# A change to a kernel

A Trainium2 kernel in Tile. Each change is traced through the code before it is run; then its result is given, and at the end why.

## The reference

~~~python
import math
import jax, jax.numpy as jnp
from jax import lax
import numpy as np
D_MODEL = 1024
BATCH = 1
SEQ = 1024
DEPTH = 2
CHUNK = 64
N_A_LAYERS = DEPTH // 2
N_B_LAYERS = DEPTH - N_A_LAYERS
RET_HEADS = 8
RET_QK_DIM = D_MODEL // RET_HEADS
RET_V_DIM = 2 * RET_QK_DIM
RET_QK_WIDTH = RET_HEADS * RET_QK_DIM
RET_WIDTH = RET_HEADS * RET_V_DIM
RET_IN_WIDTH = 2 * RET_QK_WIDTH + 2 * RET_WIDTH
DIFF_HEADS = 8
DIFF_HEAD_DIM = D_MODEL // (2 * DIFF_HEADS)
DIFF_V_DIM = 2 * DIFF_HEAD_DIM
DIFF_QK_WIDTH = DIFF_HEADS * 2 * DIFF_HEAD_DIM
DIFF_WIDTH = DIFF_HEADS * DIFF_V_DIM
DIFF_IN_WIDTH = DIFF_QK_WIDTH + DIFF_WIDTH
KV_WIDTH = DIFF_QK_WIDTH + DIFF_WIDTH
ROPE_THETA = 10000.0
Q_BLOCK = 128
EPS = 1e-6
kernel_name = "yoco_retention_diffattn_sandwich"
def rmsnorm(x, g):
    xf = x.astype(jnp.float32)
    y = xf * lax.rsqrt(jnp.mean(xf * xf, axis=-1, keepdims=True) + EPS)
    return (y * g.astype(jnp.float32)).astype(x.dtype)
def rope(x):
    s, dim = x.shape[1], x.shape[-1]
    half = dim // 2
    inv = ROPE_THETA ** (-jnp.arange(half, dtype=jnp.float32) / half)
    ang = jnp.arange(s, dtype=jnp.float32)[:, None] * inv[None, :]
    shape = (1, s) + (1,) * (x.ndim - 3) + (half,)
    cos = jnp.cos(ang).reshape(shape)
    sin = jnp.sin(ang).reshape(shape)
    xf = x.astype(jnp.float32)
    x1, x2 = xf[..., :half], xf[..., half:]
    return jnp.concatenate([x1 * cos - x2 * sin, x1 * sin + x2 * cos], axis=-1).astype(x.dtype)
def retention(q, k, v):
    b, s, h, dk = q.shape
    dv = v.shape[-1]
    n = s // CHUNK
    log_gamma = jnp.log1p(-jnp.exp2(-5.0 - jnp.arange(h, dtype=jnp.float32)))
    pos = jnp.arange(CHUNK, dtype=jnp.float32)
    diff = pos[:, None] - pos[None, :]
    decay_mask = jnp.where(diff[None] >= 0,
                           jnp.exp(jnp.maximum(diff, 0.0)[None] * log_gamma[:, None, None]),
                           0.0)
    q_decay = jnp.exp((pos[None, :] + 1.0) * log_gamma[:, None])[:, :, None]
    k_decay = jnp.exp((CHUNK - 1.0 - pos[None, :]) * log_gamma[:, None])[:, :, None]
    chunk_decay = jnp.exp(CHUNK * log_gamma)[None, :, None, None]
    def to_chunks(t):
        return t.astype(jnp.float32).reshape(b, n, CHUNK, h, t.shape[-1]).transpose(1, 0, 3, 2, 4)
    qc = to_chunks(q)
    kc = to_chunks(k) * (dk ** -0.5)
    vc = to_chunks(v)
    scores = jnp.einsum('nbhid,nbhjd->nbhij', qc, kc) * decay_mask[None, None]
    intra = jnp.einsum('nbhij,nbhje->nbhie', scores, vc)
    def step(state, inp):
        q_i, k_i, v_i = inp
        inter = jnp.einsum('bhcd,bhde->bhce', q_i * q_decay, state)
        state = state * chunk_decay + jnp.einsum('bhcd,bhce->bhde', k_i * k_decay, v_i)
        return state, inter
    state0 = jnp.zeros((b, h, dk, dv), jnp.float32)
    _, inter = lax.scan(step, state0, (qc, kc, vc))
    o = (intra + inter).transpose(1, 0, 3, 2, 4).reshape(b, s, h, dv)
    mu = jnp.mean(o, axis=-1, keepdims=True)
    var = jnp.mean(jnp.square(o - mu), axis=-1, keepdims=True)
    return (o - mu) * lax.rsqrt(var + EPS)
def diff_attention(q, k, v, lam):
    b, s, h, _, dh = q.shape
    dv = v.shape[-1]
    nblk = s // Q_BLOCK
    scale = dh ** -0.5
    qb = q.reshape(b, nblk, Q_BLOCK, h, 2, dh).transpose(1, 0, 2, 3, 4, 5)
    kf = k.astype(jnp.float32)
    vf = v.astype(jnp.float32)
    key_chunk = jnp.arange(s) // CHUNK
    neg = jnp.finfo(jnp.float32).min
    def block(args):
        q_i, i = args
        q_chunk = (i * Q_BLOCK + jnp.arange(Q_BLOCK)) // CHUNK
        mask = key_chunk[None, :] <= q_chunk[:, None]
        sc = jnp.einsum('bqhtd,bkhtd->bhtqk', q_i.astype(jnp.float32), kf) * scale
        p = jax.nn.softmax(jnp.where(mask, sc, neg), axis=-1)
        w = p[:, :, 0] - lam * p[:, :, 1]
        return jnp.einsum('bhqk,bkhe->bqhe', w, vf)
    out = lax.map(block, (qb, jnp.arange(nblk)))
    return out.transpose(1, 0, 2, 3, 4).reshape(b, s, h, dv)
def setup_inputs(seed: int = 0) -> dict:
    key = jax.random.key(seed)
    ks = jax.random.split(key, 16)
    f32 = jnp.float32
    def nrm(k, shape, scale):
        return jax.random.normal(k, shape, f32) * scale
    return {
        "x": nrm(ks[0], (BATCH, SEQ, D_MODEL), 1.0),
        "pre_norm": 1.0 + nrm(ks[1], (DEPTH, D_MODEL), 0.02),
        "post_norm": 1.0 + nrm(ks[2], (DEPTH, D_MODEL), 0.02),
        "w_in_a": nrm(ks[3], (N_A_LAYERS, D_MODEL, RET_IN_WIDTH), D_MODEL ** -0.5),
        "w_out_a": nrm(ks[4], (N_A_LAYERS, RET_WIDTH, D_MODEL), RET_WIDTH ** -0.5),
        "kv_norm": 1.0 + nrm(ks[5], (D_MODEL,), 0.02),
        "w_kv": nrm(ks[6], (D_MODEL, KV_WIDTH), D_MODEL ** -0.5),
        "w_in_b": nrm(ks[7], (N_B_LAYERS, D_MODEL, DIFF_IN_WIDTH), D_MODEL ** -0.5),
        "lam_q1": nrm(ks[8], (N_B_LAYERS, DIFF_HEAD_DIM), 0.1),
        "lam_k1": nrm(ks[9], (N_B_LAYERS, DIFF_HEAD_DIM), 0.1),
        "lam_q2": nrm(ks[10], (N_B_LAYERS, DIFF_HEAD_DIM), 0.1),
        "lam_k2": nrm(ks[11], (N_B_LAYERS, DIFF_HEAD_DIM), 0.1),
        "sub_norm_b": 1.0 + nrm(ks[12], (N_B_LAYERS, DIFF_V_DIM), 0.02),
        "w_out_b": nrm(ks[13], (N_B_LAYERS, DIFF_WIDTH, D_MODEL), DIFF_WIDTH ** -0.5),
    }
def reference(x, pre_norm, post_norm, w_in_a, w_out_a, kv_norm, w_kv, w_in_b,
              lam_q1, lam_k1, lam_q2, lam_k2, sub_norm_b, w_out_b):
    b, s, _ = x.shape
    k_shared = None
    v_shared = None
    for layer in range(DEPTH):
        h = rmsnorm(x, pre_norm[layer])
        if layer < N_A_LAYERS:
            proj = h @ w_in_a[layer]
            q = proj[..., :RET_QK_WIDTH].reshape(b, s, RET_HEADS, RET_QK_DIM)
            k = proj[..., RET_QK_WIDTH:2 * RET_QK_WIDTH].reshape(b, s, RET_HEADS, RET_QK_DIM)
            v = proj[..., 2 * RET_QK_WIDTH:2 * RET_QK_WIDTH + RET_WIDTH].reshape(b, s, RET_HEADS, RET_V_DIM)
            gate = proj[..., 2 * RET_QK_WIDTH + RET_WIDTH:]
            o = retention(rope(q), rope(k), v).reshape(b, s, RET_WIDTH)
            y = (o.astype(x.dtype) * jax.nn.silu(gate)) @ w_out_a[layer]
        else:
            j = layer - N_A_LAYERS
            if k_shared is None:
                kv = rmsnorm(x, kv_norm) @ w_kv
                k_shared = rope(kv[..., :DIFF_QK_WIDTH].reshape(b, s, DIFF_HEADS, 2, DIFF_HEAD_DIM))
                v_shared = kv[..., DIFF_QK_WIDTH:].reshape(b, s, DIFF_HEADS, DIFF_V_DIM)
            lambda_init = 0.8 - 0.6 * math.exp(-0.3 * layer)
            lam = (jnp.exp(jnp.sum(lam_q1[j].astype(jnp.float32) * lam_k1[j].astype(jnp.float32)))
                   - jnp.exp(jnp.sum(lam_q2[j].astype(jnp.float32) * lam_k2[j].astype(jnp.float32)))
                   + lambda_init)
            proj = h @ w_in_b[layer - N_A_LAYERS]
            q = rope(proj[..., :DIFF_QK_WIDTH].reshape(b, s, DIFF_HEADS, 2, DIFF_HEAD_DIM))
            gate = proj[..., DIFF_QK_WIDTH:]
            o = diff_attention(q, k_shared, v_shared, lam)
            o = rmsnorm(o, sub_norm_b[j]) * (1.0 - lambda_init)
            o = o.reshape(b, s, DIFF_WIDTH).astype(x.dtype)
            y = (o * jax.nn.silu(gate)) @ w_out_b[j]
        x = x + rmsnorm(y, post_norm[layer])
    return x
_drawn_inputs = setup_inputs
def setup_inputs(seed=0):
    import zlib
    import numpy as np
    out = dict(_drawn_inputs(seed))
    spreads = {}
    factors = {'kv_norm': 3.019, 'lam_k1': 8.0, 'lam_q2': 8.0, 'sub_norm_b': 5.363}
    for name, (base, spread) in spreads.items():
        noise = np.random.default_rng([zlib.crc32(name.encode()), seed]).standard_normal(out[name].shape)
        drawn = base * np.exp(spread * noise) if base else spread * noise
        out[name] = __import__('jax').numpy.asarray(drawn.astype(out[name].dtype))
    for name, factor in factors.items():
        out[name] = (out[name] * factor).astype(out[name].dtype)
    return out
~~~

## The kernel

This version passes the check below. Parts that the changes do not touch are left out, as marked.

~~~python
# ... lines 1 to 6 stand in the diff
from concourse import mybir
from concourse._compat import with_exitstack
from concourse.masks import make_identity
F32 = mybir.dt.float32
F32R = mybir.dt.float32r
AF = mybir.ActivationFunctionType
ALU = mybir.AluOpType
AX = mybir.AxisListType
P = 128
D = 1024
S = 1024
NC = S // P
NS = D // P
H = 8
# ... lines 21 to 24 left out
def f32(ap):
    return ap.bitcast(F32)
@with_exitstack
def yoco_kernel(ctx: ExitStack, tc: tile.TileContext, a: dict):
    nc = tc.nc
    const = ctx.enter_context(tc.tile_pool(name="const", bufs=1))
    sb = ctx.enter_context(tc.tile_pool(name="sb", bufs=1))
    dram = ctx.enter_context(tc.tile_pool(name="dram", bufs=1, space=bass.MemoryType.DRAM))
    psum = ctx.enter_context(tc.tile_pool(name="psum", bufs=1, space=bass.MemoryType.PSUM))
    ogd = dram.tile([S, 2 * D], F32, name="ogd")
    y0d = dram.tile([S, D], F32, name="y0d")
    x2d = dram.tile([S, D], F32, name="x2d")
    og2d = dram.tile([S, D], F32, name="og2d")
    qd = dram.tile([H, 4, 64, S], F32, name="qd")
    kd = dram.tile([H, 2, 2, 64, S], F32, name="kd")
# ... lines 40 to 46 stand in the diff
        return sbuf("x", shape, dt, nm)
    def wt(shape, nm, dt=F32R):
        return sbuf("w", shape, dt, nm)
    def wta(shape, nm, dt=F32R):
        return sbuf("wa", shape, dt, nm)
    def st_(shape, nm):
        return sbuf("st", shape, F32, nm)
    def kt(shape, nm, dt=F32):
        return sbuf("k", shape, dt, nm)
    def sm(n):
        return sbuf("m", [P, n], F32, "m")
    PB = {"g": 2, "s2": 2, "s": 2}
    def ps(tag, n=512):
        return psum.tile([P, n], F32, name=f"p{tag}_{next(uid)}", tag=tag, bufs=PB[tag])
    gains = const.tile([P, 25], F32, name="gains")
    g_pre0, g_pre1, g_kv, g_sub = gains[:, 0:8], gains[:, 8:16], gains[:, 16:24], gains[:, 24:25]
    ident = const.tile([P, P], F32, name="ident")
    mhalf = const.tile([P, 4], F32, name="mhalf")
    rstd = const.tile([P, NC], F32, name="rstd")
    avec = const.tile([P, NC, H], F32, name="avec")
    svec = const.tile([P, NC, H], F32, name="svec")
    s2vec = const.tile([P, NC, H], F32, name="s2vec")
    dvs = const.tile([P, 2, H], F32, name="dvs")
    mask = const.tile([P, P], F32, name="mask")
    def split(hi, lo, src, scale=None):
        if scale is None:
            nc.scalar.activation(hi, src, AF.Copy)
            nc.vector.tensor_tensor(out=lo, in0=src, in1=f32(hi), op=ALU.subtract)
        else:
            nc.scalar.activation(hi, src, AF.Copy, scale=scale)
            nc.vector.scalar_tensor_tensor(
                out=lo, in0=src, scalar=scale, in1=f32(hi), op0=ALU.mult, op1=ALU.subtract
            )
    def mm3(out, ops, first=True, last=True):
        n = 3 * len(ops)
        i = 0
        for lh, ll, rh, rl in ops:
            for l, r in ((lh, rh), (lh, rl), (ll, rh)):
                nc.tensor.matmul(out, l, r, start=(first and i == 0), stop=(last and i == n - 1))
                i += 1
    def rsqrt(out, in_, mul, add, n=1):
# ... lines 88 to 94 left out
    def load_x(c, parts=1):
        th, o = c // 4, (c % 4) * P
        n = NS // parts
        st = st_([P, NS, P], "stx")
        for i in range(parts):
            sl = slice(i * n, (i + 1) * n)
            nc.sync.dma_start(st[:, sl], a["xT"][c, :, sl])
            split(xT[th][0][:, sl, o : o + P], xT[th][1][:, sl, o : o + P], st[:, sl])
    def stats_x(c):
        xr = st_([P, D], "xr")
        nc.sync.dma_start(xr, a["x"][c * P : (c + 1) * P, :])
        junk = kt([P, D], "junk")
        ssq = sm(1)
        nc.scalar.activation(junk, xr, AF.Square, accum_out=ssq)
        r = rstd[:, c : c + 1]
        rsqrt(r, ssq, 1.0 / D, EPS)
        nc.vector.tensor_scalar(out=avec[:, c, :], in0=dvs[:, 0, :], scalar1=r, scalar2=r, op0=ALU.mult, op1=ALU.mult)
        nc.vector.tensor_scalar(out=svec[:, c, :], in0=dvs[:, 1, :], scalar1=r, scalar2=None, op0=ALU.mult)
        nc.vector.tensor_tensor(out=s2vec[:, c, :], in0=svec[:, c, :], in1=svec[:, c, :], op=ALU.mult)
    def load_qkv(h, s, tiles):
        w = wt([P, 2, 512], f"wq{h}{s}")
        tiles.append(w)
        st = st_([P, 512], "stw")
        nc.sync.dma_start(st, a["wa"][h, s, :, 0:512])
        split(w[:, 0, :], w[:, 1, :], st, g_pre0[:, s : s + 1])
    def load_gate(h, s, tiles):
        w = wta([P, 2, 2, 256], f"wg{h}{s}")
        st = st_([P, 2, 256], "stg")
        nc.sync.dma_start(st, a["wa"][h, s : s + 2, :, 512:768].rearrange("s p c -> p s c"))
        for i in range(2):
            split(w[:, i, 0], w[:, i, 1], st[:, i], g_pre0[:, s + i : s + i + 1])
            tiles.append(w[:, i])
    def load_wa(h):
        wq, wg = [], []
        for s in range(NS):
            load_qkv(h, s, wq)
            if s % 2 == 1:
                load_gate(h, s - 1, wg)
        return wq, wg
    nc.sync.dma_start(gains, a["gains"])
    load_x(0, parts=2)
    wq, wg = [], []
    load_qkv(0, 0, wq)
    load_qkv(0, 1, wq)
    load_x(1)
    for s in range(2, NS):
        load_qkv(0, s, wq)
    make_identity(nc, ident)
    nc.vector.memset(mhalf, -0.5)
    nc.sync.dma_start(dvs, a["dvs"])
    nc.sync.dma_start(cosA, a["cosA"])
    nc.sync.dma_start(ssinA, a["ssinA"])
    stats_x(0)
    for s in range(0, NS, 2):
        load_gate(0, s, wg)
    nc.sync.dma_start(mask, a["mask"])
    load_x(2)
    stats_x(1)
    w_next = (wq, wg)
    def xs(c, s):
        th, o = c // 4, (c % 4) * P
        return xT[th][0][:, s, o : o + P], xT[th][1][:, s, o : o + P]
    def gemm_qkv(pqs, wq, slabs):
        for s in slabs:
            for c, pq in pqs:
                mm3(pq, [(*xs(c, s), wq[s][:, 0, :], wq[s][:, 1, :])], s == 0, s == NS - 1)
# ... lines 161 to 168 stand in the diff
        u["us"] = r1[:, 512:1024].rearrange("p (a d) -> p a d", a=2)
        u["kk"], u["qq"], u["ss"] = (r2[:, i * 256 : i * 256 + 256].rearrange("p (a d) -> p a d", a=2) for i in range(3))
        q4 = pq[:, 0:256].rearrange("p (f e d) -> p f e d", f=2, e=2)
        o4 = lambda t: t.rearrange("p (e f d) -> p f e d", e=2, f=2)
        cb = cosA[:, c, :].unsqueeze(1).unsqueeze(1).to_broadcast([P, 2, 2, 64])
        snb = ssinA[:, c].unsqueeze(2).to_broadcast([P, 2, 2, 64])
        nc.vector.tensor_tensor(out=o4(t1), in0=q4, in1=cb, op=ALU.mult)
        nc.vector.tensor_tensor(out=o4(t2), in0=q4[:, ::-1], in1=snb, op=ALU.mult)
        nc.gpsimd.tensor_tensor(out=qk, in0=t1, in1=t2, op=ALU.add)
        split(u["v"][:, 0, :], u["v"][:, 1, :], pq[:, 256:512], avec[:, c, u["h"] : u["h"] + 1])
    def gate_and_transpose(u):
        c, qk, qkT = u["c"], u["qk"], u["qkT"]
        pgt = u["pp"][:, 0:256]
        mm3(pgt, [(*xs(c, s), u["wg"][s][:, 0, :], u["wg"][s][:, 1, :]) for s in range(NS)])
        pt = ps("s", 256)
        nc.tensor.transpose(pt[:, 0:P], qk[:, 0:P], ident)
        nc.tensor.transpose(pt[:, P:256], qk[:, P:256], ident)
        nc.scalar.activation(qkT, pt, AF.Copy)
        nc.scalar.activation(u["og"], pgt, AF.Silu, scale=rstd[:, c : c + 1])
        if c < NC - 1:
            kk = u["kk"]
            nc.scalar.activation(kk[:, 0, :], qk[:, P:256], AF.Copy)
# ... lines 191 to 203 left out
    def combine(u):
        h, c = u["h"], u["c"]
        v, us, kk, qq, ss, og = (u[x] for x in ("v", "us", "kk", "qq", "ss", "og"))
# ... lines 207 to 209 left out
        ops = [(ss[:, 0, :], ss[:, 1, :], v[:, 0, :], v[:, 1, :])]
# ... lines 211 to 217 left out
        if c < NC - 1:
            mm3(pk, [(kk[:, 0, :], kk[:, 1, :], v[:, 0, :], v[:, 1, :])])
            Un = sbuf("u", [P, 256], F32, "U")
            if c == 0:
                nc.vector.tensor_copy(Un, pk)
            else:
                nc.vector.scalar_tensor_tensor(out=Un, in0=U, scalar=g128, in1=pk, op0=ALU.mult, op1=ALU.add)
            state["U"] = Un
        st6, mv, r = sm(6), sm(2), sm(1)
        nc.vector.bn_stats(st6, pU)
        nc.vector.bn_aggr(mv, st6)
        rsqrt(r, mv[:, 1:2], s2vec[:, c, h : h + 1], EPS)
        nc.vector.scalar_tensor_tensor(out=og, in0=pU, scalar=mv[:, 0:1], in1=og, op0=ALU.subtract, op1=ALU.mult)
        nc.vector.tensor_scalar(
            out=og, in0=og, scalar1=r, scalar2=svec[:, c, h : h + 1], op0=ALU.mult, op1=ALU.mult
        )
        nc.sync.dma_start(ogd[c * P : (c + 1) * P, h * DV : (h + 1) * DV], og)
    prev = None
    early = [ps("g"), ps("g")]
    gemm_qkv(list(enumerate(early)), w_next[0], range(NS))
    for i in range(H * NC):
        h, c = divmod(i, NC)
        if c == 0:
            wq, wg = w_next
        u = {"h": h, "c": c, "wg": wg, "pp": ps("s2", 1024)}
        u["pq"] = early[i] if i < 2 else ps("g")
        if i >= 2:
            gemm_qkv([(c, u["pq"])], wq, range(0, NS // 2))
        if prev:
            score(prev)
        if i >= 2:
            gemm_qkv([(c, u["pq"])], wq, range(NS // 2, NS))
        rotate(u)
        if prev:
            combine(prev)
        gate_and_transpose(u)
        prev = u
        if h == 0 and c + 2 < NC:
            if c + 3 < NC:
                load_x(c + 3)
            stats_x(c + 2)
        if c == (1 if h else 5) and h + 1 < H:
            w_next = load_wa(h + 1)
    score(prev)
    combine(prev)
    def load_wo(src, f, gain, hi, lo):
        st = st_([P, D], "sto")
        nc.sync.dma_start(st, src[f * P : (f + 1) * P, :])
        split(hi, lo, st, gain)
        return hi, lo
    def transposed(dst_h, dst_l, src):
        for q in range(2):
            pt = ps("s2", 512)
            for j in range(4):
                f = q * 4 + j
                nc.tensor.transpose(pt[:, j * P : (j + 1) * P], src[:, f * P : (f + 1) * P], ident)
            pv = pt.rearrange("p (j q) -> p j q", j=4)
            split(dst_h[:, q * 4 : q * 4 + 4, :], dst_l[:, q * 4 : q * 4 + 4, :], pv)
    def run(steps, lags):
        for i in range(NC + max(lags)):
# ... lines 278 to 284 stand in the diff
    wo0 += [load_wo(a["woa"], f, None, wta([P, D], "woh"), wta([P, D], "wol")) for f in range(4, 8)]
    wo1 = []
    x2T = []
    T = {}
# ... lines 289 to 295 stand in the diff
        og, oh, ol = T.pop(t)
        y = kt([P, D], "y")
        for hf in range(2):
            py = ps("g")
            cs = slice(hf * 512, hf * 512 + 512)
            mm3(py, [(oh[:, f, :], ol[:, f, :], wo0[f][0][:, cs], wo0[f][1][:, cs]) for f in range(8)])
# ... lines 302 to 308 stand in the diff
        og, oh, ol = T[t]
        y = kt([P, D], "y")
        nc.sync.dma_start(y, y0d[ts_, :])
        xr = st_([P, D], "xr")
        nc.sync.dma_start(xr, a["x"][ts_, :])
        for hf in range(2):
            py = ps("g")
            cs = slice(hf * 512, hf * 512 + 512)
            mm3(py, [(oh[:, f, :], ol[:, f, :], wo1[f][0][:, cs], wo1[f][1][:, cs]) for f in range(8)])
            nc.vector.tensor_tensor(out=y[:, cs], in0=py, in1=y[:, cs], op=ALU.add)
        ssq, r = sm(1), sm(1)
        nc.scalar.activation(og, y, AF.Square, accum_out=ssq)
        rsqrt(r, ssq, 1.0 / D, EPS)
        nc.vector.scalar_tensor_tensor(out=y, in0=y, scalar=r, in1=gp0, op0=ALU.mult, op1=ALU.mult)
        nc.vector.tensor_tensor(out=xr, in0=y, in1=xr, op=ALU.add)
        nc.sync.dma_start(x2d[ts_, :], xr)
        ssq2, r2 = sm(1), sm(1)
        nc.scalar.activation(og, xr, AF.Square, accum_out=ssq2)
        rsqrt(r2, ssq2, 1.0 / D, EPS)
        nc.scalar.activation(y, xr, AF.Copy, scale=r2)
        T[t] = y
    def fin1(t):
        th, o = t // 4, (t % 4) * P
        if t % 4 == 0:
            x2T.append([xt([P, NS, 512], f"x2T{th}{hl}") for hl in range(2)])
        transposed(x2T[th][0][:, :, o : o + P], x2T[th][1][:, :, o : o + P], T.pop(t))
    run([lambda t: prep(0, t), gemm0], [0, 1])
    run([lambda t: prep(1, t), gemm1, fin1], [0, 1, 2])
    tabB = const.tile([P, 2 * S], F32, name="tabB", tag="tab")
# ... lines 338 to 415 stand in the diff
        lam = st_([P, 256], "lam")
        nc.sync.dma_start(lam, a["lam"].to_broadcast([P, 256]))
        le = sm(2)
        lp = st_([P, 2, 64], "lp")
        lv = lam.rearrange("p (a b d) -> p a b d", a=2, b=2)
        nc.vector.tensor_tensor(out=lp, in0=lv[:, :, 0, :], in1=lv[:, :, 1, :], op=ALU.mult)
        nc.vector.tensor_reduce(out=le, in_=lp, axis=AX.X, op=ALU.add)
        nc.scalar.activation(le, le, AF.Exp)
# ... lines 424 to 430 stand in the diff
        nt = 512 * (th + 1)
        q = wta([P, 2, 512], "q")
        nc.sync.dma_start(f32(q), qd[h, :, :, tk].rearrange("(t s) d k -> (s d) t k", t=2))
        if th == 0:
            kh = wta([P, 2, 512], "kh")
            kht = [kh[:, 0], kh[:, 1]]
            src = kd[h, 0, :, :, 0:nt].rearrange("t d k -> d t k")
            nc.sync.dma_start(f32(kh)[0:64], src)
            nc.sync.dma_start(f32(kh)[64:128], src)
            kv = wta([P, 2, 512], "kv")
            kl, v = kv[:, 0], f32(kv)[:, 1].rearrange("p (c e) -> p c e", c=4)
        else:
            kht = [wta([P, S], "kh"), wta([P, S], "kh")]
            for t in range(2):
                nc.sync.dma_start(f32(kht[t])[0:64], kd[h, 0, t])
                nc.sync.dma_start(f32(kht[t])[64:128], kd[h, 0, t])
            kl = wta([P, S], "kl")
# ... lines 448 to 465 stand in the diff
            cs = slice(c0, min(nk, c0 + 512))
            nc.tensor.matmul(sc[:, cs], q[:, t, qs], kht[t][:, cs], start=True, stop=False)
            nc.tensor.matmul(sc[:, cs], q[rows, t, qs], kl[rows, cs], start=False, stop=True)
        nc.vector.memset(sc[0:64, nk - 64 : nk], NEG)
        nc.vector.tensor_reduce(out=nm[:, t : t + 1], in_=sc[:, :nk], axis=AX.X, op=ALU.max, negate=True)
        pr = u["P"][t][:, :nk]
        nc.scalar.activation(pr, sc[:, :nk], AF.Exp, bias=nm[:, t : t + 1], accum_out=s_[:, t : t + 1])
        if t == 1:
            rc, cf, w = u["rc"], u["cf"], u["P"][0][:, :nk]
            nc.vector.reciprocal(rc, s_)
            nc.vector.tensor_scalar(
                out=cf, in0=s_[:, 0:1], scalar1=rc[:, 1:2], scalar2=nlam, op0=ALU.mult, op1=ALU.mult
# ... lines 478 to 485 stand in the diff
        pt = ps("s")
        for k in range(k0, k1, P):
# ... lines 488 to 518 stand in the diff
        heads = {}
        def fetch(k):
            if k < len(blocks) and blocks[k][:2] not in heads:
                h, th = blocks[k][:2]
                if (th, h // 2) not in projected:
                    return False
                heads[h, th] = load_head(h, th)
            return True
        for k in range(len(blocks) + 2):
            while not fetch(k):
                yield None
            fetch(k + 2)
            c_ = None
            if k < len(blocks):
                h, th, j = blocks[k]
                c_ = {"n": k, "h": h, "th": th, "j": j, "nk": (th * 4 + j + 1) * P, "hd": heads[h, th]}
            if c_:
                scores(c_, 0)
                yield 0.11 * (c_["nk"] // P)
            if a_:
                values(a_)
                yield 0.22 * (a_["nk"] // P)
            if c_:
                scores(c_, 1)
                yield 0.11 * (c_["nk"] // P)
            if b_:
                turn(b_, 0)
                yield 0.44
                if b_["nk"] > 512:
                    turn(b_, 1)
# ... lines 549 to 574 stand in the diff
                f = q * 4 + j
                nc.tensor.transpose(pt[:, j * P : (j + 1) * P], og[:, f * P : (f + 1) * P], ident)
            pv = pt.rearrange("p (j q) -> p j q", j=4)
            split(oh[:, q * 4 : q * 4 + 4, :], ol[:, q * 4 : q * 4 + 4, :], pv)
        T[t] = oh, ol
    def out_gemm(t):
        ts_ = slice(t * P, (t + 1) * P)
        oh, ol = T.pop(t)
        y = kt([P, D], "y")
        xr = st_([P, D], "xr")
        nc.sync.dma_start(xr, x2d[ts_, :])
        sq2, sq, r = sm(2), sm(1), sm(1)
        junk = kt([P, 512], "junk")
        for hf in range(2):
            cs = slice(hf * 512, hf * 512 + 512)
            py = ps("g")
            for f in range(8):
                mm3(py, [(oh[:, f, :], ol[:, f, :], wob[f][0][:, cs], wob[f][1][:, cs])], f == 0, f == 7)
# ... lines 593 to 599 stand in the diff
        rsqrt(r, sq, 1.0 / D, EPS)
        for hf in range(2):
            cs = slice(hf * 512, hf * 512 + 512)
# ... lines 603 to 643 stand in the diff
    tok = np.arange(S, dtype=f)
    def table(half):
        inv = np.power(f(10000.0), -np.arange(half, dtype=f) / f(half))
        ang = tok[:, None] * inv[None, :]
        return np.cos(ang), np.sin(ang)
    c, s = table(64)
    cosA = np.ascontiguousarray(c.reshape(NC, P, 64).transpose(1, 0, 2))
    s = s.reshape(NC, P, 64).transpose(1, 0, 2)
    ssinA = np.ascontiguousarray(np.stack([-s, s], axis=2))
    c, s = table(32)
    cosB = np.ascontiguousarray(np.tile(c.T, (4, 1)))
    sinB = np.ascontiguousarray(np.tile(s.T, (4, 1)))
    lg = np.log1p(-np.exp2(-5.0 - np.arange(H)))
# ... lines 657 to 659 left out
    return {
        "cosA": cosA.astype(f),
        "ssinA": ssinA.astype(f),
        "cosB": cosB.astype(f),
        "sinB": sinB.astype(f),
# ... lines 665 to 667 left out
def _layout(i):
# ... lines 669 to 676 left out
    wa = np.concatenate([qk.reshape(D, H, 256), v, g], axis=2)
    wa = wa.reshape(NS, P, H, 768).transpose(2, 0, 1, 3)
# ... lines 679 to 683 left out
    wb = np.stack([np.concatenate([rot(m[:, :1024]), m[:, 1024:].reshape(D, 4, 256)], axis=2) for m in (wi, wkv)])
    wb = wb.reshape(2, NS, P, 4, 512).transpose(0, 3, 1, 2, 4)
# ... lines 686 to 715 left out
~~~

## The check

Each version is built for the chip and then run in the instruction-level simulator with its race detector on. The run must end, and the outputs must be finite and agree with the reference within bounds. A version can fail by a data race, a semaphore race, a deadlock, NaN or inf, wrong values, a read of memory that it has not written, or a refusal by the build. The simulator fills memory that was never written with NaN and refuses most reads of bytes that still belong to an earlier tile. Tile gives a tile its slot at its first write; tiles of one tag take their slots in the order in which the code first writes them, while other ready work may be reordered; a deadlock over slots is found when the kernel is built. The race detector takes semaphore waits and drains, with what follows from them, as order. Queue order serves between TensorE's matmuls and transposes, except in the row-tile case below; on another engine it does not order a compute instruction's write after an earlier compute instruction's read, whatever the distance. It also counts as data races, when nothing orders them, two engines on one PSUM bank and 32-partition quadrant, reads included; two matmuls from different row tiles of one tiling mode into one bank and quadrant; and two Pool instructions in which different Q7 cores both read or both write the same 16 partitions, the cores being counted from each operand's start partition. A wait on an engine's compute instruction covers its earlier compute instructions. Most reads of SBUF or PSUM bytes last written under another tensor's name are refused, padding included.

## Change 1, to the kernel above

~~~diff
--- before.py
+++ after.py
@@ -1,6 +1,5 @@
 import math
 from contextlib import ExitStack
-from itertools import islice
 import numpy as np
 import concourse.bass as bass
 import concourse.tile as tile
@@ -40,7 +39,7 @@
     vd = dram.tile([S, D], F32, name="vd")
     gd = dram.tile([S, D], F32, name="gd")
     uid = iter(range(1 << 30))
-    BUFS = {"x": 4, "w": 12, "wa": 8, "st": 5, "k": 6, "m": 48, "u": 2}
+    BUFS = {"x": 4, "w": 10, "wa": 8, "st": 4, "k": 4, "p0": 2, "p1": 1, "wT": 2, "ob": 2, "m": 48, "u": 2}
     def sbuf(tag, shape, dt, nm):
         return sb.tile(shape, dt, name=f"{nm}_{next(uid)}", tag=tag, bufs=BUFS[tag])
     def xt(shape, nm, dt=F32R):
@@ -161,8 +160,8 @@
     def rotate(u):
         c = u["c"]
         pq, pp, wg = u["pq"], u["pp"], u["wg"]
-        a1 = kt([P, 1024], "a1")
-        r1, r2 = kt([P, 1024], "r1", F32R), kt([P, 768], "r2", F32R)
+        a1 = sbuf("p0", [P, 1024], F32, "a1")
+        r1, r2 = sbuf("wT", [P, 1024], F32R, "r1"), kt([P, 768], "r2", F32R)
         t1, t2, qk, og = (a1[:, i * 256 : i * 256 + 256] for i in range(4))
         u.update(qk=qk, qkT=t1, sc=t2[:, 0:P], og=og)
         u["v"] = r1[:, 0:512].rearrange("p (a d) -> p a d", a=2)
@@ -278,7 +277,7 @@
             for f, lag in zip(steps, lags):
                 if 0 <= i - lag < NC:
                     f(i - lag)
-    gp0 = const.tile([P, D], F32, name="gp0", tag="gp")
+    gp0 = sbuf("p1", [P, D], F32, "gp0")
     nc.sync.dma_start(gp0, a["post"][0:1, :].to_broadcast([P, D]))
     xw = [xt([P, 4, D], f"xw{hl}") for hl in range(2)]
     wo0 = [load_wo(a["woa"], f, None, xw[0][:, f, :], xw[1][:, f, :]) for f in range(4)]
@@ -289,7 +288,7 @@
     def prep(grp, t):
         og = st_([P, D], "og")
         nc.sync.dma_start(og, ogd[t * P : (t + 1) * P, grp * D : (grp + 1) * D])
-        oh, ol = kt([P, NS, P], "oh", F32R), kt([P, NS, P], "ol", F32R)
+        oh, ol = sbuf("p0", [P, NS, P], F32R, "oh"), sbuf("wT", [P, NS, P], F32R, "ol")
         transposed(oh, ol, og)
         T[t] = [og, oh, ol]
     def gemm0(t):
@@ -302,7 +301,7 @@
             nc.scalar.activation(y[:, cs], py, AF.Copy)
         nc.sync.dma_start(y0d[t * P : (t + 1) * P, :], y)
         f = 8 + t
-        wtag = wt if t < 6 else wta
+        wtag = wt if t < 5 else wta
         wo1.append(load_wo(a["woa"], f, None, wtag([P, D], "woh"), wtag([P, D], "wol")))
     def gemm1(t):
         ts_ = slice(t * P, (t + 1) * P)
@@ -338,78 +337,72 @@
     cosB, sinB = tabB[:, 0:S], tabB[:, S:]
     nc.sync.dma_start(cosB, a["cosB"])
     nc.sync.dma_start(sinB, a["sinB"])
-    gp = const.tile([P, D], F32, name="gp1", tag="gp")
+    def project(X, p, ths, late=None):
+        gain = g_pre1 if X == 0 else g_kv
+        wb = []
+        for s in range(NS):
+            st = st_([P, 512], "stb")
+            nc.sync.dma_start(st, a["wb"][X, p, s])
+            w = wt([P, 2, 512], f"wb{X}{p}{s}")
+            split(w[:, 0, :], w[:, 1, :], st, gain[:, s : s + 1])
+            wb.append(w)
+        if late:
+            late()
+        for th in ths:
+            tk = slice(th * 512, th * 512 + 512)
+            xh, xl = x2T[th]
+            pab = []
+            for half in range(2):
+                cs = slice(half * P, half * P + P)
+                pp = ps("g")
+                for s in range(NS):
+                    mm3(pp, [(wb[s][:, 0, cs], wb[s][:, 1, cs], xh[:, s, :], xl[:, s, :])], s == 0, s == NS - 1)
+                    if s < NS - 1:
+                        yield 0.65
+                pab.append(pp)
+                if half == 0:
+                    yield 0.65
+            pA, pB = pab
+            scale = 0.125 if X == 0 else 1.0
+            ta, tb = kt([P, 2, 512], "ta"), kt([P, 2, 512], "tb")
+            for dst, src, tab in ((ta[:, 0], pA, cosB), (tb[:, 0], pA, sinB), (ta[:, 1], pB, sinB), (tb[:, 1], pB, cosB)):
+                nc.vector.scalar_tensor_tensor(
+                    out=dst, in0=src, scalar=scale, in1=tab[:, tk], op0=ALU.mult, op1=ALU.mult
+                )
+            nc.gpsimd.tensor_tensor(out=ta[:, 0], in0=ta[:, 0], in1=ta[:, 1], op=ALU.subtract)
+            nc.gpsimd.tensor_tensor(out=tb[:, 0], in0=tb[:, 0], in1=tb[:, 1], op=ALU.add)
+            for half, yy in enumerate((ta[:, 0], tb[:, 0])):
+                yhl = kt([P, 2, 512], "yhl", F32R)
+                split(yhl[:, 0], yhl[:, 1], yy)
+                r0 = half * 32
+                for hl in range(2):
+                    for t in range(2):
+                        rows = f32(yhl)[t * 64 : t * 64 + 64, hl, :]
+                        if X == 0:
+                            slot = 2 * t + (hl if t == 0 else 1 - hl)
+                            dst = qd[2 * p : 2 * p + 2, slot, r0 : r0 + 32, tk]
+                        else:
+                            dst = kd[2 * p : 2 * p + 2, hl, t, r0 : r0 + 32, tk]
+                        nc.sync.dma_start(dst, rows)
+            yield 0.65
+            vg = st_([P, 4, 256], "vg")
+            for j in range(4):
+                js = slice(j * P, j * P + P)
+                pv = ps("g", 256)
+                for s in range(0, NS, 2):
+                    ops = [(xh[:, i, js], xl[:, i, js], wb[i][:, 0, 256:], wb[i][:, 1, 256:]) for i in (s, s + 1)]
+                    mm3(pv, ops, s == 0, s == NS - 2)
+                    if s < NS - 2:
+                        yield 0.65
+                nc.scalar.activation(vg[:, j], pv, AF.Copy)
+                if j < 3:
+                    yield 0.65
+            dst = (gd if X == 0 else vd)[tk, p * 256 : p * 256 + 256].rearrange("(j q) e -> q j e", j=4)
+            nc.sync.dma_start(dst, vg)
+            if X == 1:
+                projected.add((th, p))
+            yield 0.65
     projected = set()
-    def project(th):
-        tk = slice(th * 512, th * 512 + 512)
-        xh, xl = x2T[th]
-        for p in range(4):
-            for X in range(2):
-                gain = g_pre1 if X == 0 else g_kv
-                wb = []
-                for s in range(NS):
-                    st = st_([P, 512], "stb")
-                    nc.sync.dma_start(st, a["wb"][X, p, s])
-                    w = wt([P, 2, 512], f"wb{X}{p}{s}")
-                    split(w[:, 0, :], w[:, 1, :], st, gain[:, s : s + 1])
-                    wb.append(w)
-                pab = []
-                for half in range(2):
-                    cs = slice(half * P, half * P + P)
-                    pp = ps("g")
-                    for s in range(NS):
-                        mm3(pp, [(wb[s][:, 0, cs], wb[s][:, 1, cs], xh[:, s, :], xl[:, s, :])], s == 0, s == NS - 1)
-                        if s < NS - 1:
-                            yield 0.65
-                    pab.append(pp)
-                    if half == 0:
-                        yield 0.65
-                pA, pB = pab
-                scale = 0.125 if X == 0 else 1.0
-                ta, tb = kt([P, 2, 512], "ta"), kt([P, 2, 512], "tb")
-                for dst, src, tab in ((ta[:, 0], pA, cosB), (tb[:, 0], pA, sinB), (ta[:, 1], pB, sinB), (tb[:, 1], pB, cosB)):
-                    nc.vector.scalar_tensor_tensor(
-                        out=dst, in0=src, scalar=scale, in1=tab[:, tk], op0=ALU.mult, op1=ALU.mult
-                    )
-                nc.gpsimd.tensor_tensor(out=ta[:, 0], in0=ta[:, 0], in1=ta[:, 1], op=ALU.subtract)
-                nc.gpsimd.tensor_tensor(out=tb[:, 0], in0=tb[:, 0], in1=tb[:, 1], op=ALU.add)
-                for half, yy in enumerate((ta[:, 0], tb[:, 0])):
-                    yhl = kt([P, 2, 512], "yhl", F32R)
-                    split(yhl[:, 0], yhl[:, 1], yy)
-                    r0 = half * 32
-                    for hl in range(2):
-                        for t in range(2):
-                            rows = f32(yhl)[t * 64 : t * 64 + 64, hl, :]
-                            if X == 0:
-                                slot = 2 * t + (hl if t == 0 else 1 - hl)
-                                dst = qd[2 * p : 2 * p + 2, slot, r0 : r0 + 32, tk]
-                            else:
-                                dst = kd[2 * p : 2 * p + 2, hl, t, r0 : r0 + 32, tk]
-                            nc.sync.dma_start(dst, rows)
-                yield 0.65
-                vg = kt([P, 4, 256], "vg")
-                for j in range(4):
-                    c = th * 4 + j
-                    js = slice(j * P, j * P + P)
-                    pv = ps("g", 256)
-                    for s in range(0, NS, 2):
-                        ops = [(xh[:, i, js], xl[:, i, js], wb[i][:, 0, 256:], wb[i][:, 1, 256:]) for i in (s, s + 1)]
-                        mm3(pv, ops, s == 0, s == NS - 2)
-                        if s < NS - 2:
-                            yield 0.65
-                    if X == 1:
-                        nc.vector.tensor_copy(vg[:, j], pv)
-                    elif th == 0:
-                        nc.scalar.activation(vg[:, j], pv, AF.Silu)
-                    else:
-                        nc.scalar.activation(vg[:, j], pv, AF.Copy)
-                    if j < 3:
-                        yield 0.65
-                dst = (gd if X == 0 else vd)[tk, p * 256 : p * 256 + 256].rearrange("(j q) e -> q j e", j=4)
-                nc.sync.dma_start(dst, vg)
-                if X == 1:
-                    projected.add((th, p))
-                yield 0.65
     nlam = const.tile([P, 1], F32, name="nlam")
     gsub = const.tile([P, 1], F32, name="gsub")
     def lambdas():
@@ -424,7 +417,6 @@
         nc.vector.tensor_tensor(out=nlam, in0=le[:, 1:2], in1=le[:, 0:1], op=ALU.subtract)
         nc.vector.tensor_scalar(out=nlam, in0=nlam, scalar1=-LAM_INIT, scalar2=None, op0=ALU.add)
         nc.vector.tensor_scalar(out=gsub, in0=g_sub, scalar1=1.0 - LAM_INIT, scalar2=None, op0=ALU.mult)
-    arena = []
     def load_head(h, th):
         tk = slice(th * 512, th * 512 + 512)
         hs = slice(h * P, h * P + P)
@@ -448,18 +440,15 @@
             v = wta([P, NC, P], "v", F32)
         nc.sync.dma_start(f32(kl), kd[h, 1, :, :, 0:nt].rearrange("t d k -> (t d) k"))
         nc.sync.dma_start(v, vd[0:nt, hs].rearrange("(c p) e -> p c e", p=P))
-        g = None
-        if th == 0:
-            g = wta([P, 4, P], "gt", F32)
-            nc.sync.dma_start(g, gd[tk, hs].rearrange("(c p) e -> p c e", p=P))
-        return q, kht, kl, v, g, sm(4), sm(4)
+        return q, kht, kl, v, sm(4), sm(4), sbuf("ob", [P, 4, P], F32, "ob")
     def scores(u, t):
-        q, kht, kl, v, g, sq, r = u["hd"]
-        n, nk, j = u["n"], u["nk"], u["j"]
+        q, kht, kl, v, sq, r, ob = u["hd"]
+        nk, j = u["nk"], u["j"]
         qs = slice(j * P, (j + 1) * P)
         rows = slice(t * 64, t * 64 + 64)
         if t == 0:
-            u.update(nm=sm(2), sum=sm(2), rc=sm(2), cf=sm(1), P=[arena[0][:, n % 2 * 2 + i] for i in range(2)])
+            pr = [sbuf("p0", [P, S], F32, "p0"), sbuf("p1", [P, S], F32, "p1")]
+            u.update(nm=sm(2), sum=sm(2), rc=sm(2), cf=sm(1), P=pr)
         nm, s_ = u["nm"], u["sum"]
         sc = ps("s2", 1024)
         for c0 in range(0, nk, 512):
@@ -478,8 +467,10 @@
             )
             nc.vector.scalar_tensor_tensor(out=w, in0=pr, scalar=cf, in1=w, op0=ALU.mult, op1=ALU.add)
     def turn(u, i):
-        n, w = u["n"], u["P"][0]
-        wT = arena[1][:, n % 2]
+        w = u["P"][0]
+        if i == 0:
+            u["wT"] = sbuf("wT", [P, S], F32, "wT")
+        wT = u["wT"]
         k0, k1 = i * 512, min(u["nk"], i * 512 + 512)
         if k0 >= k1:
             return
@@ -488,31 +479,26 @@
             nc.tensor.transpose(pt[:, k - k0 : k - k0 + P], w[:, k : k + P], ident)
         nc.scalar.activation(wT[:, k0:k1], pt[:, : k1 - k0], AF.Copy)
     def values(u):
-        q, kht, kl, v, g, sq, r = u["hd"]
-        n, h, j, th = u["n"], u["h"], u["j"], u["th"]
+        q, kht, kl, v, sq, r, ob = u["hd"]
+        h, j, th, wT = u["h"], u["j"], u["th"], u["wT"]
         b = th * 4 + j
-        wT = arena[1][:, n % 2]
-        ob = arena[1][:, 2 + n // 4 % 2].rearrange("p (o j e) -> p o j e", o=2, j=4)
         po = ps("s", P)
         for kb in range(b + 1):
             nc.tensor.matmul(po, wT[:, kb * P : (kb + 1) * P], v[:, kb, :], start=(kb == 0), stop=(kb == b))
-        o = ob[:, 0, j]
-        nc.scalar.activation(o, po, AF.Copy, scale=u["rc"][:, 0:1])
-        nc.scalar.activation(ob[:, 1, j], o, AF.Square, accum_out=sq[:, j : j + 1])
+        nc.scalar.activation(ob[:, j], po, AF.Copy, scale=u["rc"][:, 0:1])
+        junk = sbuf("u", [P, P], F32, "junk")
+        nc.scalar.activation(junk, ob[:, j], AF.Square, accum_out=sq[:, j : j + 1])
         last = th == 1 and h == H - 1
         if not last and j < 3:
             return
         j0, j1 = (j, j + 1) if last else (0, 4)
         m = j1 - j0
         rsqrt(r[:, j0:j1], sq[:, j0:j1], 1.0 / P, EPS, m)
-        o, w_ = ob[:, 0, j0:j1], ob[:, 1, j0:j1]
-        rb = r[:, j0:j1].unsqueeze(2).to_broadcast([P, m, P])
-        if th == 0:
-            nc.gpsimd.tensor_tensor(out=o, in0=o, in1=g[:, j0:j1], op=ALU.mult)
-        nc.gpsimd.tensor_tensor(out=w_, in0=o, in1=rb, op=ALU.mult)
+        o = ob[:, j0:j1]
+        nc.gpsimd.tensor_tensor(out=o, in0=o, in1=r[:, j0:j1].unsqueeze(2).to_broadcast([P, m, P]), op=ALU.mult)
         t0 = th * 512
         dst = og2d[t0 + j0 * P : t0 + j1 * P, h * P : h * P + P].rearrange("(c p) e -> p c e", p=P)
-        nc.sync.dma_start(dst, w_)
+        nc.sync.dma_start(dst, o)
     def attention(units):
         a_, b_ = None, None
         blocks = [(h, th, j) for h, th in units for j in range(4)]
@@ -549,26 +535,35 @@
                     yield 0.3
             a_, b_ = b_, c_
     wob = []
-    gp1 = const.tile([P, D], F32, name="gp1", tag="gp")
-    def load_wob():
+    out_const = {}
+    def load_wob(i):
+        t = [xt([P, 4, D], f"wob{hl}") for hl in range(2)]
+        for f in range(4):
+            wob.append(load_wo(a["wob"], i * 4 + f, gsub, t[0][:, f, :], t[1][:, f, :]))
+    def load_rest():
+        gp1 = wt([P, D], "gp1", F32)
         nc.sync.dma_start(gp1, a["post"][1:2, :].to_broadcast([P, D]))
+        out_const["gp"] = gp1
         t = [xt([P, 4, D], f"wob{hl}") for hl in range(2)]
-        for f in range(8):
-            if f < 4:
-                wob.append(load_wo(a["wob"], f, gsub, t[0][:, f, :], t[1][:, f, :]))
-            else:
-                wob.append(load_wo(a["wob"], f, gsub, wt([P, D], "wobh"), wt([P, D], "wobl")))
-            yield 0.5
+        for f in range(4):
+            wob.append(load_wo(a["wob"], 4 + f, gsub, t[0][:, f, :], t[1][:, f, :]))
+            yield 0.6
+    def gate_rows(ts):
+        for t in ts:
+            g = st_([P, D], "g")
+            nc.sync.dma_start(g, gd[t * P : (t + 1) * P, :])
+            nc.scalar.activation(g, g, AF.Silu)
+            nc.sync.dma_start(gd[t * P : (t + 1) * P, :], g)
     def out_prep(t):
         ts_ = slice(t * P, (t + 1) * P)
         og = st_([P, D], "og")
         nc.sync.dma_start(og, og2d[ts_, :])
+        g = st_([P, D], "g")
+        nc.sync.dma_start(g, gd[ts_, :])
         if t >= 4:
-            g = st_([P, D], "g")
-            nc.sync.dma_start(g, gd[ts_, :])
             nc.scalar.activation(g, g, AF.Silu)
-            nc.vector.tensor_tensor(out=og, in0=og, in1=g, op=ALU.mult)
-        oh, ol = kt([P, NS, P], "oh", F32R), kt([P, NS, P], "ol", F32R)
+        nc.gpsimd.tensor_tensor(out=og, in0=og, in1=g, op=ALU.mult)
+        oh, ol = wt([P, NS, P], "oh"), wt([P, NS, P], "ol")
         for q in range(2):
             pt = ps("s")
             for j in range(4):
@@ -593,7 +588,7 @@
                 if f < 7:
                     yield 0.65
             nc.scalar.activation(junk, py, AF.Square, accum_out=sq2[:, hf : hf + 1])
-            nc.vector.tensor_tensor(out=y[:, cs], in0=py, in1=gp1[:, cs], op=ALU.mult)
+            nc.vector.tensor_tensor(out=y[:, cs], in0=py, in1=out_const["gp"][:, cs], op=ALU.mult)
             if hf == 0:
                 yield 0.65
         nc.vector.tensor_tensor(out=sq, in0=sq2[:, 0:1], in1=sq2[:, 1:2], op=ALU.add)
@@ -603,41 +598,46 @@
             nc.vector.scalar_tensor_tensor(out=y[:, cs], in0=y[:, cs], scalar=r, in1=xr[:, cs], op0=ALU.mult, op1=ALU.add)
             nc.sync.dma_start(a["out"][ts_, cs], y[:, cs])
         yield 0.65
-    def out_proj(ts):
-        ts = list(ts)
-        out_prep(ts[0])
-        for i, t in enumerate(ts):
-            if i + 1 < len(ts):
-                out_prep(ts[i + 1])
+    attended = []
+    def out_proj():
+        out_prep(0)
+        for t in range(NC):
+            while t == 3 and not attended:
+                yield None
+            if t + 1 < NC:
+                out_prep(t + 1)
             yield from out_gemm(t)
     def chain(*gens):
         for g in gens:
             yield from g
-    def weave(main, side, fill, steps=1 << 30):
+    def weave(main, side, fill):
         credit = 0.0
         for c in main:
             credit = 0.6 if c is None else credit + fill
-            while credit > 0 and steps > 0:
+            while credit > 0:
                 v = next(side, None)
                 if v is None:
                     break
                 credit -= v
-                steps -= 1
-    for _ in project(0):
-        pass
+    def jobs():
+        for p in range(1, 3):
+            for X in range(2):
+                yield from project(X, p, (0, 1))
+        for th in range(2):
+            for X in range(2):
+                yield from project(X, 3, (th,), late=lambda: load_wob(0) if (th, X) == (1, 0) else None)
+        gate_rows(range(4))
+        yield from load_rest()
+        yield from out_proj()
+    for X in range(2):
+        for _ in project(X, 0, (0, 1)):
+            pass
     lambdas()
-    arena += [xt([P, 4, S], f"arena{i}", F32) for i in range(2)]
-    att = attention([(h, 0) for h in range(H)] + [(h, 1) for h in range(H)])
-    gemm = project(1)
-    att1 = 5
-    att = attention([(h, 0) for h in range(H)] + [(h, 1) for h in range(H)])
-    split_at = (H * 4 + att1 * 4) * 4 + att1 * 4
-    weave(islice(att, split_at), gemm, 0.65)
+    att = attention([(2 * p + i, th) for p in range(4) for th in range(2) for i in range(2)])
+    gemm = jobs()
+    weave(att, gemm, 1.0)
+    attended.append(True)
     for _ in gemm:
-        pass
-    outs = chain(load_wob(), out_proj(range(NC)))
-    weave(att, outs, 0.7, 8 + 16 * 3)
-    for _ in outs:
         pass
 def _constants():
     f = np.float32
~~~

### Trace

1. The hunks, in order.
 - Import: `islice` goes.
 - `BUFS`: w 12 to 10, st 5 to 4, k 6 to 4; new tags p0 (2), p1 (1), wT (2), ob (2).
 - `rotate`: a1 moves to p0, r1 to wT.
 - `gp0`: const to p1. `prep`: oh to p0, ol to wT. `gemm0`: w tiles for t < 5, else wa.
 - `project(X, p, ths, late)`: weights loaded once for several token halves; gate stored raw to `gd`; vg on tag st.
 - `load_head`: no gate tile, new `ob`. `scores`, `turn`, `values`: arena slices become p0, p1, wT, ob and a "u" junk tile; og2d gets o*r without gate.
 - `load_wob`, `load_rest`, `gate_rows`, `out_prep`: wob in x tiles, gp1/oh/ol in w tiles, gate applied in `out_prep`.
 - `out_proj`, `weave`, `jobs`: new interleaving, guard `attended` at t == 3.

2. Space, per partition. Before: x 64, w 48, wa 32, st 20, k 24, u 2, const gp 4 = 194 KiB. After: x 64, w 40, wa 32, st 16, k 16, p0 8, p1 4, wT 8, ob 4, u 2 = 194 KiB. The m tag and remaining const tiles are unchanged, so the sum does not grow.

3. Can retention block on slots? Unit i's a1 and r1 die in `combine(prev)` of trip i+1; trip i+2 takes those slots, so two suffice. `load_wa` wants 8 w tiles with 8 old ones alive and 10 slots; the other six wait for the old head's c = 7 GEMM, which needs none of the new tiles. The held st tiles block nobody else at h >= 1. Closed.

4. Output of layer 0. `gemm0` at t = 5, 6, 7 asks for six wa tiles while wo0 holds all eight until the GEMM of t = 7. Two "sto" tiles can be held meanwhile; two st slots remain for `og` of t = 6 and 7. In `gemm1`, og(t+1), og(t), xr(t) are three of four st slots. y lives to `fin1`, two or three of four k slots. gp0 is the sole p1 tile until the last `gemm1`. Closed.

5. Attention tiles. Trip k writes p0(k), reads p0(k-1) in `turn`, and reads wT(k-2) in `values`. Two slots each do. p1(k) dies inside `scores(c_, 1)`. Reads stop at nk, exactly the written width. The Pool multiply has `ob` in SBUF and is elementwise in place, so it is legal; the Trainium skill's PSUM page bars Pool only from PSUM.

6. Late binding of `late`: the lambda is called while the `for` variables still hold (th, X), so `load_wob(0)` runs once, at (1, 0). Both x slots of x2T[0] are free after the last th = 0 projection. gsub is written earlier by `lambdas()`.

7. Question: is og2d rows 0 to 511 complete before `out_prep(0)` is emitted? Tile derives dependencies from traced accesses, so a read emitted before its producer gets no wait on it. The guard `while t == 3 and not attended` covers only t >= 3; `out_prep(0)` to `out_prep(3)` precede it. What remains is the credit count in `weave`.

8. Side steps. One `project` half yields 15 times in the two GEMM halves, 1 after rotation, 15 in the v loop, 1 at the end: 32 steps of 0.65. Pairs p = 1, 2 give 256 steps; p = 3 gives 128; total 384 steps = 249.6. `load_rest` adds 4 x 0.6 = 2.4, reaching 252.0. The next `next` enters `out_proj` and emits `out_prep(0)` and `out_prep(1)`.

9. Main yields. `credit + fill` adds 1.0 per non-None yield, whatever its value. Trip 0 yields 2, trip 1 yields 3, others 4, plus one when b_ has nk > 512. Blocks per pair: 8 of th = 0, then 8 of th = 1. Through trip 31: 2 + 3 + 120 + 15 = 140.

10. Stalls. Block 16 needs 96 steps (62.4), 68 supplied: passes. Block 24 needs 83.2, 101 supplied: passes. Block 32 needs (0, 2), added in step 224; with 140 supplied, 216 steps have run (140.4). Eight None yields each set credit to 0.6 and run one step, leaving -0.05 at 145.6. From there supply is yields + 5.55. Block 40 needs 166.4, has 178.55. Block 48 needs 208, has 217.55. Block 56 needs (1, 3) at 249.6; through trip 55 the yields are 2 + 3 + 54 x 4 + 24 = 245, so supply is 250.55: passes, and two `load_rest` steps have run (250.8).

11. Trip 56. Yield 246, after `scores(56, 0)`: supply 251.55, `load_rest` steps to 251.4 and 252.0. Yield 247, after `values(54)`: supply 252.55, credit 0.55 > 0, so `out_proj` starts and emits `nc.sync.dma_start(og, og2d[ts_, :])` for rows 0 to 127, then 128 to 255.

12. Who has written columns 896 to 1023 of those rows? Block 55 is h = 7, th = 0, j = 3. `last` is false for th = 0, so j = 0, 1, 2 return early and the only og2d store of that head is in `values(55)`. That runs in trip 57, after yields 248, 249 and 250. So the load is emitted three yields before the sole writer, and block 54 (j = 2) wrote nothing to og2d. The head 7 columns are unwritten at the read; Tile can only place the later store after it.

13. Other reads: gd is complete at `gate_rows`, because all X = 0 projections precede it; rows 0 to 511 are silu'd once and t >= 4 in `out_prep`. wob is appended in order 0 to 7. w then holds gp1 and up to four oh/ol tiles of ten.

14. Weighing: slots and space hold. The certain fault is `out_prep(0)` loading og2d[0:128, 896:1024] before any write. The margin is three whole yields, independent of the schedule, and no printed guard stops it. The forecast is a read of never-written DRAM, whose NaN fill would otherwise flow through the gate multiply and the GEMM into the output.

Verdict before the run: it reads memory that it has not written, or goes out of bounds (chance of passing: 6 in 100).

### Result

The version produced NaN or inf.

~~~text
NonfiniteError: og2d_69 has 16384 nan elements, 12.5%
~~~

## Trying a fix

Step 12 found it: the 16384 NaN elements are 128 rows by head 7's 128 columns, 12.5% of the 128 by 1024 block of `og2d` that `out_prep(0)` reads before `values(55)` stores. `out_prep(1)` shares the slip. Both need to wait for that store.

~~~diff
--- before.py
+++ after.py
@@ -500,4 +500,6 @@
         dst = og2d[t0 + j0 * P : t0 + j1 * P, h * P : h * P + P].rearrange("(c p) e -> p c e", p=P)
         nc.sync.dma_start(dst, o)
+        if th == 0 and h == H - 1:
+            attended.append(th)
     def attention(units):
         a_, b_ = None, None
@@ -601,7 +603,9 @@
     attended = []
     def out_proj():
+        while not attended:
+            yield None
         out_prep(0)
         for t in range(NC):
-            while t == 3 and not attended:
+            while t == 3 and len(attended) < 2:
                 yield None
             if t + 1 < NC:
~~~

The list gets its first entry only after head 7's th = 0 store, so rows 0 to 511 are complete when `out_prep(0)` is traced. The second entry, after `weave`, still guards rows 512 upward. `weave` breaks on None, and attention needs nothing from `out_proj`, so no endless wait arises. No tile is added; the space total stays. What remains is a fault in the last steps that the NaN hid, such as slots or values. Chance of passing: 88 in 100.

The patched version passed the check.

The pass confirms that holding `out_prep(0)` for the first entry of `attended` is enough, with slots, space and values sound in the simulator; the patched version was not run on a chip. It cures the fault without surplus order, since rows 0 to 511 need head 7's th = 0 store. It gives up only the start of `out_proj` at yield 247. The three changes, in two hunks, ran only together. One sentence of the try needs a limit: the NaN could hide wrong values, but not a deadlock over slots in change 1, which the build would have refused before the run.

## Why change 1 failed

A load from DRAM gets a wait only on stores already traced, so in a weave of two generators the order in which their steps are traced decides it. Each load must be traced after the stores that it needs, by a guard before it or by an order that the code fixes. Before the change, `islice(att, split_at)` ran every th = 0 block before `out_proj` began, and the cap `8 + 16 * 3` on side steps kept `out_prep(4)` until attention had ended. The change dropped both and put a guard only at t == 3.

A chip would be harmed (not run): by the code's order the load precedes the store, so stale DRAM enters the output.

The trace in hindsight. The forecast was right. Step 12 decided it, on the yield count of steps 8 to 11; recounted, 384 steps, 245 yields through trip 55, eight stalled yields and the 5.55 offset all hold. Step 9's "others 4" fails only in trips 64 and 65, past the fault, which yield 3 times and once. The pass of the patched version settles the slot doubts of steps 3, 4 and 5 and the reads of step 13 for the whole simulated run.

To carry over. When a producer and a consumer are interleaved by a credit count, and the consumer's loads go through DRAM, check for each load, the first included, that the last store which it needs is traced before it. A guard on that store does this whatever the credits are; without a guard, the yields have to be counted.
